# A change to a kernel

A Trainium2 kernel in Tile. Each change is traced through the code before it is run; then its result is given, and at the end why.

## The inputs

From the reference program:

~~~python
D_MODEL = 1024
BATCH = 1
SEQ = 512
DEPTH = 4
N_MIXERS = 4
N_A = (DEPTH + 3) // 4
N_B = (DEPTH + 2) // 4
N_C = (DEPTH + 1) // 4
N_D = DEPTH // 4
HEAD_DIM = 64
NORM_EPS = 1e-5
FFN_HIDDEN = ((8 * D_MODEL + 3 * 256 - 1) // (3 * 256)) * 256
RW_HEADS = D_MODEL // HEAD_DIM
RW_N = HEAD_DIM
RW_DECAY_LORA = 64
RW_AAA_LORA = 64
RW_GATE_LORA = 128
RW_GN_EPS = 64e-5
SW_Q_HEADS = 16
SW_KV_HEADS = 2
SW_GROUP = SW_Q_HEADS // SW_KV_HEADS
SW_WINDOW = 128
SW_BLOCK = 128
ROPE_THETA = 10000.0
SG_CHUNK = 128
SG_WIDTH = 2 * D_MODEL
SG_GROUPS = 16
SG_GROUP_DIM = SG_WIDTH // SG_GROUPS
GLA_HEADS = 4
GLA_DK = D_MODEL // 2
GLA_DV = D_MODEL
GLA_HK = GLA_DK // GLA_HEADS
GLA_HV = GLA_DV // GLA_HEADS
GLA_GATE_LORA = 16
GLA_TAU = 16.0
GLA_CHUNK = 64
kernel_name = 'hybrid_interleaved_rwkv7_swa_sgu_gla'
~~~

The reference program's inputs, by name, type and shape:

~~~text
x: float32 [1, 512, 1024]
positions: int32 [1, 512]
norm_mix: float32 [4, 1024]
norm_ffn: float32 [4, 1024]
ffn_w_in: float32 [4, 1024, 5632]
ffn_w_out: float32 [4, 2816, 1024]
norm_final: float32 [1024]
rw_mu: float32 [1, 6, 1024]
rw_w_rkv: float32 [1, 3, 1024, 1024]
rw_w0: float32 [1, 1024]
rw_w1: float32 [1, 1024, 64]
rw_w2: float32 [1, 64, 1024]
rw_a0: float32 [1, 1024]
rw_a1: float32 [1, 1024, 64]
rw_a2: float32 [1, 64, 1024]
rw_g1: float32 [1, 1024, 128]
rw_g2: float32 [1, 128, 1024]
rw_k_k: float32 [1, 1024]
rw_k_a: float32 [1, 1024]
rw_r_k: float32 [1, 16, 64]
rw_gn_g: float32 [1, 1024]
rw_gn_b: float32 [1, 1024]
rw_w_o: float32 [1, 1024, 1024]
sw_w_qkv: float32 [1, 1024, 1280]
sw_b_qkv: float32 [1, 1280]
sw_sinks: float32 [1, 16]
sw_w_o: float32 [1, 1024, 1024]
sw_b_o: float32 [1, 1024]
sg_w_in: float32 [1, 1024, 4096]
sg_b_in: float32 [1, 4096]
sg_ln_g: float32 [1, 2048]
sg_ln_b: float32 [1, 2048]
sg_w_s: float32 [1, 16, 128, 128]
sg_b_s: float32 [1, 16, 128]
sg_w_o: float32 [1, 2048, 1024]
sg_b_o: float32 [1, 1024]
gla_w_in: float32 [1, 1024, 3088]
gla_w_a2: float32 [1, 16, 512]
gla_b_a: float32 [1, 512]
gla_gn_g: float32 [1, 1024]
gla_w_o: float32 [1, 1024, 1024]
~~~

## The kernel

This version passes the check below. Parts that the changes do not touch are left out, as marked.

~~~python
import bisect
import math
import re
from contextlib import ExitStack
import concourse.bass as bass
import concourse.tile as tile
from concourse import mybir
F32 = mybir.dt.float32
F32R = mybir.dt.float32r
I32 = mybir.dt.int32
AF = mybir.ActivationFunctionType
ALU = mybir.AluOpType
AX = mybir.AxisListType
PSUM = bass.MemoryType.PSUM
P = 128
S = 512
D = 1024
KT = D // P
HID = 2816
HT = HID // P
NB = S // P
# ... lines 22 to 63 left out
        self.buf, self.dims, self.p0, self.lo, self.steps = buf, dims, p0, lo, steps
# ... lines 65 to 80 left out
        dims, p0, lo = [], self.p0, self.lo
# ... lines 82 to 91 left out
    def rearrange(self, pattern, **sizes):
        left, right = [[g.strip("()").split() for g in re.findall(r"\([^)]*\)|\S+", x)] for x in pattern.split("->")]
        at = {}
        for g, (n, s) in zip(left, self.dims):
            known = math.prod(sizes.get(w, 1) for w in g)
            for w in reversed(g):
                m = sizes[w] if w in sizes else n // known
                at[w] = (m, s)
                s *= m
        dims = []
        for g in right:
            n, s = at[g[-1]]
            for w in reversed(g[:-1]):
                assert at[w][0] == 1 or at[w][1] == n * s, pattern
                n *= at[w][0]
            dims.append((n, s))
        return self.derive(dims, lambda t: t.rearrange(pattern, **sizes))
# ... lines 109 to 159 left out
    def tile(self, shape, dtype, name):
        b = Buf(self, shape, dtype, name)
        self.bufs_made.append(b)
        dims, s = [], 1
        for n in reversed(shape[1:]):
            dims.insert(0, (n, s))
            s *= n
        return View(b, [(shape[0], 0)] + dims, 0, 0, ())
class Op:
    __slots__ = ("i", "eng", "call", "deps", "outs", "wait", "cost", "lat", "table", "bufs", "ready", "end", "done", "columns", "form", "turn")
# ... lines 170 to 174 left out
class Program:
# ... lines 176 to 181 left out
        self.tensor, self.vector, self.scalar = Engine(self, "PE", nc.tensor), Engine(self, "DVE", nc.vector), Engine(self, "ACT", nc.scalar)
        self.gpsimd, self.sync = Engine(self, "POOL", nc.gpsimd), Engine(self, "SP", nc.sync)
        self.cold, self.warm, self.fills, self.form = 0.0, None, 0, (P, P, 0, 0)
# ... lines 185 to 187 left out
    def add(self, eng, call, cost, lat):
# ... lines 189 to 201 left out
    def record(self, eng, what, args, kw):
# ... lines 203 to 219 left out
        for v, w in [(v, False) for v in reads] + [(v, True) for v in writes]:
# ... lines 221 to 225 left out
            p0, p1, lo, hi = v.box()
            keep = []
# ... lines 228 to 241 left out
        columns = sum(v.free() == 1 and v is not views[0] and n > 1 for v in views)
# ... lines 243 to 263 left out
    def run(self):
# ... lines 265 to 284 left out
        while order < n:
# ... lines 286 to 293 left out
            for e, lst in avail.items():
                cand, floor = None, None
                for _, i, op in lst:
# ... lines 297 to 314 left out
                    elif s < floor:
# ... lines 316 to 324 left out
            if e == "PE" and self.warm and op.ready > 0.0:
                now["PE"] = self.keep_warm(now["PE"], s, work)
                if now["PE"] > s or self.ahead_of_cold(now, s, op, work):
                    continue
            avail[e].remove((op.turn, i, op))
            if op.table and op.table != table and not (table and op.table in ALSO.get(table, ())):
                table = op.table
            cost = op.cost
# ... lines 333 to 339 stand in the diff
                if work.get(tick - 1, 0.0) < self.BUSY:
                    self.cold += cost
                    cost *= 2
                self.count(work, self.TICK, s, cost, op.columns)
            end = s + cost
            now[e] = end
            fin = end + op.lat
            if op.lat == 2000.0:
# ... lines 348 to 361 left out
            for o in op.outs:
                raw = o.deps[op]
                if o.eng == e and e == "PE" or o.eng == "":
                    t = end
                elif o.eng == e:
                    t = (fin if raw else end) if op.lat != 2000.0 else fin
                else:
                    t = fin if raw else (end + self.SEM if op.lat != 2000.0 else fin)
# ... lines 370 to 376 left out
    def keep_warm(self, now, s, work):
# ... lines 378 to 382 left out
        while True:
            c = 224.0 + (self.TURN if self.form[:2] != (P, P) else 0.0)
# ... lines 385 to 389 left out
            self.form = P, P, 0, 0
# ... lines 391 to 397 left out
    def ahead_of_cold(self, now, s, op, work):
# ... lines 399 to 410 left out
        for _ in range(n):
            cost = 224.0 + (self.TURN if self.form[:2] != (P, P) else 0.0)
            if work.get(int(t // self.TICK) - 1, 0.0) < self.BUSY:
                cost *= 2
            self.form = P, P, 0, 0
# ... lines 416 to 433 left out
        part = min(1.0, ((n + 1) * span - t) / cost)
# ... lines 435 to 444 left out
class K:
    def __init__(self, prog, d, es):
# ... lines 447 to 450 left out
        self.ps = self.pool("ps", 8, space=PSUM)
        nc, c = self.nc, self.const
        self.ident = c.tile([P, P], F32, name="ident")
# ... lines 454 to 456 left out
            t, i = self.ps.tile_pool.tile([P, S], F32, name="ps")[:, :P], self.ident.real()
# ... lines 458 to 472 left out
    def weight_pools(self, raw, part, es=None, **kw):
        self.wr = self.pool("wr", raw, es, **kw)
        self.wh = self.pool("wh", part, es, **kw)
        self.wl = self.pool("wl", part, es, **kw)
# ... lines 477 to 486 left out
    def load_cols(self):
        nc = self.nc
        vec = self.const.tile([P, 2 * P], F32, name="vec")
        for t in range(2):
            raw = self.sm.tile([P, P], F32, name="vraw")
# ... lines 492 to 499 left out
    def slot(self, dt=F32):
        return self.big.tile([P, S], dt, name="slot")
# ... lines 502 to 507 left out
    def bank(self):
        return self.ps.tile([P, S], F32, name="ps")
    def weights(self, view, nk, n, pool=False):
        nc = self.nc
        raw = self.wr.tile([P, 1024], F32, name="wraw")
        hi = self.wh.tile([P, 1024], F32R, name="whi")
        lo = self.wl.tile([P, 1024], F32R, name="wlo")
        m = nk * n
        dst = raw[:, :m]
        nc.sync.dma_start(dst if len(view.shape) == 2 else dst.rearrange("p (k n) -> p k n", k=nk), view)
        nc.scalar.copy(hi[:, :m], raw[:, :m])
        (nc.gpsimd if pool else nc.vector).tensor_sub(lo[:, :m], raw[:, :m], hi[:, :m])
        r = lambda t: t[:, :m].rearrange("p (k n) -> p k n", k=nk)
        return r(hi), r(lo)
    def split(self, src, hi, lo):
        self.nc.scalar.copy(hi, src)
        self.nc.vector.tensor_sub(lo, src, hi)
    def mm3(self, out, ah, al, bh, bl, start, stop):
        mm = self.nc.tensor.matmul
        mm(out, ah, bh, start=start, stop=False, skip_group_check=True)
        mm(out, ah, bl, start=False, stop=False, skip_group_check=True)
        mm(out, al, bh, start=False, stop=stop, skip_group_check=True)
    def gemm(self, w, x, evac, ncol=P):
        ps = self.bank()
        hi, lo = self.weights(w, KT, ncol)
# ... lines 533 to 539 left out
    def gemm_tok(self, w, c0, x, evac, late=False):
        ps = [self.bank() for _ in range(NB)]
        v = w.rearrange("(k p) n -> p k n", p=P)
        ks = self.order(x)
        runs = [ks[i:i + 2] for i in range(0, len(ks), 2)]
# ... lines 545 to 548 left out
        for run in runs:
            parts = [(r, self.weights(v[:, r[0]:r[0] + 2, c0:c0 + S], 2, S)) for r in run]
            for b in range(NB):
                t = slice(b * P, (b + 1) * P)
                for r, (hi, lo) in parts:
                    for j, k in enumerate(r):
                        xh, xl = x[k]
# ... lines 556 to 562 left out
    def finish(self, half, nh):
# ... lines 564 to 566 left out
        for b in bs:
            sq = self.slot()
# ... lines 569 to 575 left out
        for u in range(2):
# ... lines 577 to 584 left out
            for j in range(2):
# ... lines 586 to 593 left out
                xh, xl = self.nx[k]
# ... lines 595 to 597 left out
    def parts(self, ts):
        out = []
        for t in ts:
            n = t.shape[-1]
            hi, lo = self.pair()
# ... lines 603 to 628 left out
    def rcol(self, b0=0, b1=NB):
        nc = self.nc
        ms, col = [self.sm.tile([P, NB], F32, name=n)[:, :b1 - b0] for n in ("ms", "rcol")]
# ... lines 632 to 656 left out
    def rstd(self, ms=None):
        nc = self.nc
        if ms is None:
            col = self.rcol()
        else:
            col = self.sm.tile([P, NB], F32, name="rcol")
            self.rsqrt(col, ms)
        ps = self.bank()
# ... lines 665 to 682 left out
    def add_row(self, ap):
        for nh in range(2):
            row = self.row(ap[:, nh * S:(nh + 1) * S])
# ... lines 686 to 688 left out
    def ffn(self, i, g_next):
        nc, d = self.nc, self.d
        col = self.rcol()
# ... lines 692 to 696 left out
        for n, part in enumerate(PARTS):
# ... lines 698 to 711 left out
        at = {v: k for k, v in self.LEFT.items()}
# ... lines 713 to 720 left out
        for name, ps in self.seven(w, S, x, nsub, apart=last and self.kind == 'final'):
# ... lines 722 to 728 left out
    def seven(self, w, W, x, nsub=4, rows=False, apart=False):
# ... lines 730 to 732 left out
        def load(q):
            t = []
            for k, n in us:
                raw = self.wr.tile([P, 1024], F32, name="wraw")[:, :n * W]
# ... lines 737 to 739 left out
        def add(a, q):
            for (k, n), t in zip(us, a):
                nc.gpsimd.dma_start(t, w[q][:, k * W:(k + n) * W], accum_op=ALU.add)
        def mm(key, ps, raw, first, last):
            xs = x(key)
            for u, (k0, n) in enumerate(us):
                hi = self.wh.tile([P, 1024], F32R, name="whi")[:, :n * W]
                lo = self.wl.tile([P, 1024], F32R, name="wlo")[:, :n * W]
                self.split(raw[u], hi, lo)
                if rows:
                    for j in range(W // P):
                        for k in range(n):
                            xh, xl = xs[(k0 + k) // 2]
# ... lines 753 to 803 left out
    def hidden(self, w, W, x, col, neg, gs, kh):
        nc = self.nc
        got, gate = {}, {}
        def copy(ps):
            e = [self.slot()[:, :W] for _ in range(2)]
            for b in range(2):
                nc.scalar.copy(e[b], ps[b])
            return e
        def give(up, half):
# ... lines 813 to 815 left out
            for j0 in range(0, W // P, 2):
                ps = self.bank()
                n = min(2, W // P - j0)
                for j in range(n):
                    for b in range(2):
                        nc.tensor.transpose(ps[:, (j * 2 + b) * P:(j * 2 + b + 1) * P], up[b][:, (j0 + j) * P:(j0 + j + 1) * P], self.ident)
                t = self.more()[:, :n * 256]
                nc.scalar.copy(t, ps[:, :n * 256])
                gs.setdefault((kh, half), []).append(t)
        for name, ps in self.seven(w, W, x):
            if name in ('m1', 'm5'):
                got[name] = copy(ps)
            elif name == 'm2':
                gate[0] = got['m1']
                for b in range(2):
                    nc.vector.tensor_add(gate[0][b], ps[b], gate[0][b])
                    nc.scalar.activation(gate[0][b], gate[0][b], AF.Silu, scale=col[:, b:b + 1])
            elif name == 'm3':
# ... lines 834 to 836 left out
            elif name == 'm6':
# ... lines 838 to 840 left out
            elif name == 'm7':
                for b in range(2):
                    nc.vector.tensor_add(got['m5'][b], ps[b], got['m5'][b])
            else:
                gate[1] = [self.slot()[:, :W] for _ in range(2)]
                for b in range(2):
                    nc.scalar.activation(gate[1][b], ps[b], AF.Silu, scale=col[:, b + 2:b + 3])
                give(got['m5'], 1)
            yield
    def out_proj(self, w, x, last=True):
        for nh in range(2):
            c = slice(nh * S, nh * S + S)
# ... lines 853 to 857 left out
    def rope_tables(self):
# ... lines 859 to 868 left out
        for nm, off in (("cos", 0.25), ("sin", 0.0)):
            n = self.slot()
            nc.vector.tensor_scalar(n, ang, 0.15915494309189535, off, op0=ALU.mult, op1=ALU.add)
            nc.vector.tensor_scalar(n, n, magic, None, op0=ALU.add)
            nc.vector.tensor_scalar(n, n, magic, off, op0=ALU.subtract, op1=ALU.subtract)
            r = self.slot()
            nc.vector.scalar_tensor_tensor(r, n, -6.28125, ang, op0=ALU.mult, op1=ALU.add)
            nc.vector.scalar_tensor_tensor(r, n, -0.0019350051879882812, r, op0=ALU.mult, op1=ALU.add)
            nc.vector.scalar_tensor_tensor(r, n, -3.0199159819567e-07, r, op0=ALU.mult, op1=ALU.add)
# ... lines 878 to 882 left out
            nc.vector.tensor_scalar(sin[q * 32:(q + 1) * 32, :], sin[q * 32:(q + 1) * 32, :], -1.0, None, op0=ALU.mult)
        return cos, sin
    def rwkv(self, g, g_next, slots):
        nc, d = self.nc, self.d
        ex, inner, early, wide, tall = [ExitStack() for _ in range(5)]
        keepers = self.pool("rk", 16, ex)
        self.rw = self.pool("rw", 1, inner)
        one = lambda name, dt=F32, w=S: self.rw.tile([P, w], dt, name=name)
# ... lines 891 to 897 stand in the diff
        xq, tp = self.pool("xq", 8, tall), self.pool("tp", 3, tall)
        hn = self.h
        ms = self.token_squares()
        v = self.v = self.load_cols()
# ... lines 902 to 918 stand in the diff
            ps = self.bank()
# ... lines 920 to 925 stand in the diff
            nc.sync.dma_start(hn[k], d['x_t'][k * P:(k + 1) * P, :])
            nc.vector.scalar_tensor_tensor(hn[k], hn[k], g(k), rbc if k else near, op0=ALU.mult, op1=ALU.mult)
            b = xq.tile([P, S], F32, name="xx")
            nc.vector.tensor_sub(b[:, 1:], hn[k][:, :S - 1], hn[k][:, 1:])
            nc.vector.tensor_scalar(b[:, 0:1], hn[k][:, 0:1], -1.0, None, op0=ALU.mult)
            xx.append(b)
            hi, lo = self.weights(d['rw_w_k'][k * P:(k + 1) * P, :], 1, D)
            x = mixed(2, k)
            for n in range(KT):
                c = slice(n * P, (n + 1) * P)
                self.mm3(ps[n], hi[:, 0, c], lo[:, 0, c], *x, k == 0, k == KT - 1)
# ... lines 937 to 964 stand in the diff
        tall.close()
        cp = self.pool("cp", 1, early)
        mk = cp.tile([P, 7 * 64 + 1], F32, name="mk")
        nc.sync.dma_start(mk, d['rw_masks'])
        m = lambda j: mk[:, j * 64:(j + 1) * 64]
        self.mk = dict(prod=mk[:, :2 * P], low=(m(4), m(5)), b16=m(6), even=mk[:, 7 * 64:])
        ka1 = cp.tile([P, KT], F32, name="ka1")
        for p in range(KT):
            nc.vector.tensor_scalar(ka1[:, p:p + 1], v['rw_k_a'](p), -1.0, 1.0, op0=ALU.mult, op1=ALU.add)
# ... lines 974 to 978 left out
        self.pl["et"] = self.pl["mt"] = xp
        def ahead(n):
            cs = slice(n * 256, n * 256 + 256)
            wa, g2 = lp.tile([P, 256], F32, name="wa"), lp.tile([P, 256], F32, name="g2")
            nc.sync.dma_start(wa[:64], d['rw_w2'][0][:, cs])
            nc.sync.dma_start(wa[64:], d['rw_a2'][0][:, cs])
            nc.sync.dma_start(g2, d['rw_g2'][0][:, cs])
            half = slice((n % 2) * 256, (n % 2) * 256 + 256)
            sb = dict(n=n, pairs=(2 * n, 2 * n + 1), cs=cs, wa=wa, g2=g2, v=[vt[b][n // 2][:, half] for b in range(NB)])
            subs.append(sb)
            self.rwkv_prepare(sb, rf, kf, twa, keep, sel, rs, ka1)
# ... lines 990 to 994 left out
        def centre(t, m, ps):
            heads = lambda a: a.rearrange("p (h c) -> p h c", h=8)
            nc.scalar.copy(t, ps)
            nc.vector.tensor_reduce(m, heads(t), axis=AX.X, op=ALU.add)
            nc.vector.tensor_scalar(m, m, 1.0 / 64, None, op0=ALU.mult)
            nc.vector.tensor_sub(heads(t), heads(t), m.unsqueeze(2).to_broadcast([P, 8, 64]))
# ... lines 1001 to 1023 left out
    def rwkv_out_proj(self, oo, k0, k1):
        nc = self.nc
        W = 256
        for n in range(D // W):
            c = slice(n * W, (n + 1) * W)
            ps = [self.bank() for _ in range(2)]
            for k in range(k0, k1, 2):
                raw, hi, lo = self.part("et"), self.part("et", F32R), self.part("et", F32R)
                nc.sync.dma_start(raw.rearrange("p (k n) -> p k n", k=2), self.d['rw_w_o'][k * P:(k + 2) * P, c].rearrange("(k p) n -> p k n", p=P))
                nc.scalar.copy(hi, raw)
                nc.vector.tensor_sub(lo, raw, hi)
                for b in range(NB):
                    o, t = ps[b // 2][:, (b % 2) * W:(b % 2 + 1) * W], slice(b * P, (b + 1) * P)
                    for j in range(2):
                        r = slice(j * W, (j + 1) * W)
                        xh, xl = oo[k + j]
                        self.mm3(o, xh[:, t], xl[:, t], hi[:, r], lo[:, r], k + j == k0 and b % 2 == 0, k + j == k1 - 1)
            for b in range(NB):
                nc.vector.tensor_add(self.h[b][:, c], ps[b // 2][:, (b % 2) * W:(b % 2 + 1) * W], self.h[b][:, c])
    def part(self, name, dt=F32, w=S):
        p = self.pl[name]
        return p.tile([P, w], dt, name="slot" if p is self.big else name)
    def rwkv_prepare(self, sb, rf, kf, twa, keep, sel, rs, ka1):
        nc, v = self.nc, self.v
        C, G = 64, 2
        NC = S // C
        DEC = math.exp(-0.5)
        col = lambda j: slice(j * P, (j + 1) * P)
        sb['pend'] = pend = self.sm.tile([P, G, NC], F32, name="pend")
        sb['bonus'] = bonus = self.sm.tile([P, NB, G, 2], F32, name="bonus")
        sb['qk'], sb['kb'], sb['kn'] = [], [], []
        rs3 = rs.rearrange("p (b j) -> p b j", b=NB)
        ew = []
        for i, p in enumerate(sb['pairs']):
            sw, a = self.part("ew"), self.part("ew")
            ew.append((sw, a))
            for t, q, nm in ((sw, slice(0, 64), 'rw_w0'), (a, slice(64, P), 'rw_a0')):
                ps = self.bank()
                nc.tensor.matmul(ps, sb['wa'][q, col(i)], twa[q], start=True, stop=True)
                nc.scalar.activation(t, ps, AF.Sigmoid, bias=v[nm](p))
        for i, p in enumerate(sb['pairs']):
# ... lines 1065 to 1072 left out
            e, ei, kk, wide, kn = [self.part("et") for _ in range(5)]
            nc.vector.tensor_tensor_scan(sw, keep, sw, 0.0, op0=ALU.mult, op1=ALU.add)
            nc.scalar.activation(e, sw, AF.Exp, scale=-DEC)
            nc.scalar.activation(ei, sw, AF.Exp, scale=DEC)
            nc.scalar.copy(wide.rearrange("p (b h d) -> p b h d", b=NB, h=2), rs3[:, :, 2 * p:2 * p + 2].unsqueeze(3).to_broadcast([P, NB, 2, 64]))
            nc.vector.tensor_copy(pend[:, i, :], self.blocks(e, NC)[:, :, C - 1])
            ps = self.bank()
            for b in range(NB):
                nc.tensor.transpose(ps[:, col(b)], wide[:, col(b)], self.ident)
            nc.vector.scalar_tensor_tensor(kk, kf[p], v['rw_k_k'](p), ps, op0=ALU.mult, op1=ALU.mult)
            for c in range(2):
                nc.vector.tensor_mul(mid(qk, c)[:, :, 1:], nat(kk)[:, :, c, 1:], nat(e)[:, :, c, :C - 1])
                nc.vector.tensor_copy(mid(qk, c)[:, :, 0], nat(kk)[:, :, c, 0])
            nc.scalar.activation(kn, a, AF.Identity, scale=v['rw_k_a'](p), bias=ka1[:, p:p + 1])
            nc.vector.tensor_mul(a, a, ei)
            nc.vector.scalar_tensor_tensor(inner(kb), nat(kk), -1.0, nat(a), op0=ALU.mult, op1=ALU.mult)
            nc.vector.tensor_mul(kn, kn, kf[p])
            nc.vector.tensor_mul(outer(kb), nat(kn), nat(ei))
            nc.vector.scalar_tensor_tensor(kn, rf[p], v['rw_r_k'](p), kn, op0=ALU.mult, op1=ALU.mult)
            nc.vector.tensor_mul(outer(qk), nat(rf[p]), nat(e))
# ... lines 1093 to 1105 stand in the diff
        if hf == 0:
            sb['pr'] = self.part("pr" if sb['n'] % 2 else "pa", w=8 * S)
        for i in range(2):
            ps = [self.bank(), self.bank()]
            for c in range(4):
                t = slice((hf * 4 + c) * P, (hf * 4 + c + 1) * P)
                for h in range(2):
                    q = slice(h * 64, (h + 1) * 64)
                    qk = sb['qk'][i].rearrange("p (b x c) -> p b x c", b=NB, x=4)[q, hf * 2 + c // 2, c % 2:c % 2 + 3:2, :]
                    nc.tensor.matmul(ps[h][:, c * P:(c + 1) * P], sb['kb'][i][q, t], qk, start=c == 0, stop=True, skip_group_check=True)
            for h in range(2):
                j = hf * 4 + i * 2 + h
                nc.vector.tensor_mul(two(sb['pr'][:, j * S:(j + 1) * S]), two(ps[h]), mk['prod'].unsqueeze(1).to_broadcast([P, 2, 2 * P]))
    def rwkv_inverse(self, sb):
        nc, mk = self.nc, self.mk
        col = lambda j: slice(j * P, (j + 1) * P)
        zx, n, tt = [self.part("et") for _ in range(3)]
        nc.sync.dma_start(tt[:, :256], self.d['rw_eye'])
        z = sb['pr']
        zc = z.rearrange("p (u t) -> p t u", u=16)
        for k in range(4):
            r, o = slice(k * 32, k * 32 + 32), k % 2 * 32 + (P if k < 2 else 64)
            nc.scalar.copy(zx[r].rearrange("p (t x u) -> p x t u", t=16, x=2), zc[r, o:o + 32, :].rearrange("p (x t) u -> p x t u", x=2))
# ... lines 1129 to 1131 left out
        nc.vector.scalar_tensor_tensor(n3, nb[:, :, 0, :], mk['even'], nb[:, :, 1, :], op0=ALU.mult, op1=ALU.add)
        for i in range(0, 16, 2):
            if i:
                w = n[:, :2 * i * i].rearrange("p (c j m) -> p c j m", c=2, j=i)
                nc.vector.tensor_mul(w, n3[:, i:i + 2, :i].unsqueeze(2).to_broadcast([P, 2, i, i]), t3[:, :i, :i].unsqueeze(1).to_broadcast([P, 2, i, i]))
                nc.vector.tensor_reduce(t3[:, :i, i:i + 2].rearrange("p j c -> p c j"), w, axis=AX.X, op=ALU.add)
            nc.vector.scalar_tensor_tensor(t3[:, :i + 1, i + 1], t3[:, :i + 1, i], n3[:, i + 1, i:i + 1], t3[:, :i + 1, i + 1], op0=ALU.mult, op1=ALU.add)
        nc.scalar.copy(zx.rearrange("p (j b i) -> p j b i", j=16, b=2), t3.unsqueeze(2).to_broadcast([P, 16, 2, 16]))
# ... lines 1140 to 1143 left out
        halves = [(slice(0, 64), j) for j in range(8)], [(slice(64, P), j) for j in range(8)]
        blocks = [x for pair in zip(*halves) for x in pair]
        part = lambda t, r, j: t[r, j * 64:(j + 1) * 64]
        sb['inv'] = []
        for k in range(2):
# ... lines 1149 to 1152 left out
            for lv in range(2):
                ps = self.bank()
                for r, j in blocks:
                    nc.tensor.matmul(part(ps, r, j), part(t0 if lv == 0 else u, r, j), self.ident[r, r], start=True, stop=True)
                if lv == 0:
                    nc.scalar.copy(u, ps)
                else:
                    t0 = self.part("mt")
                    nc.scalar.copy(t0, ps)
# ... lines 1162 to 1173 left out
    def rwkv_direct(self, sb):
        nc = self.nc
        for i in range(2):
            ps = [self.bank() for _ in range(2)]
            kt, tp = self.part("mt"), self.bank()
            for b in range(NB):
                nc.tensor.transpose(tp[:, b * P:(b + 1) * P], sb['qk'][i][:, b * 256 + 64:b * 256 + 192], self.ident)
            nc.scalar.copy(kt, tp)
            for bb in range(2):
                for b in range(2):
                    for h in range(2):
                        for c, ru in ((0, slice(64, P)), (1, slice(0, 64))):
# ... lines 1186 to 1191 left out
    def rwkv_chain(self, sb, tg):
        nc, mk = self.nc, self.mk
        C, G, W = 64, 2, 256
        col = lambda j: slice(j * P, (j + 1) * P)
        hc = lambda i, h: slice(i * P + h * 64, i * P + (h + 1) * 64)
        mm = lambda *a, **k: nc.tensor.matmul(*a, skip_group_check=True, **k)
        lo, hi = slice(0, 64), slice(64, P)
        halves = (lo, hi), (hi, lo)
        heads = [(i, h) for i in range(G) for h in range(2)]
# ... lines 1201 to 1203 left out
        nc.vector.tensor_mul(bm, sb['bonus'].rearrange("p b g h -> p b (g h)"), self.vm[:, :, n * 4:n * 4 + 4])
# ... lines 1205 to 1260 left out
    def rwkv_out(self, sb, ys, tg):
        nc = self.nc
        H, W = 8, 256
        hd = lambda t: t.rearrange("p (h c) -> p h c", h=H)
        bc = lambda t, n=H: t.unsqueeze(2).to_broadcast([P, n, 64])
        N = len(ys) * H
        var, rs = [self.sm.tile([P, 2 * H], F32, name=n)[:, :N] for n in ("gvar", "grs8")]
        for k, (hf, y) in enumerate(ys):
            sq = self.part("out")
# ... lines 1270 to 1273 left out
        for k, (hf, y) in enumerate(ys):
            nc.vector.tensor_mul(hd(y), hd(y), bc(rs[:, k * H:(k + 1) * H]))
            bv = self.part("out")
            for j in range(2):
                b = hf * 2 + j
                for i in range(4):
                    nc.scalar.activation(bv[:, j * W + i * 64:j * W + i * 64 + 64], sb['v'][b][:, i * 64:i * 64 + 64], AF.Identity,
                                         scale=sb['bonus'][:, b, i // 2, i % 2:i % 2 + 1], bias=sb['bm'][:, b, i:i + 1])
# ... lines 1282 to 1295 left out
    def row(self, ap, n=S):
# ... lines 1297 to 1301 left out
    def swa(self, g_next):
# ... lines 1303 to 1308 left out
        after, past = [self.lay.tile([P, P], F32, name=m) for m in ("after", "past")]
# ... lines 1310 to 1313 left out
        _, rbc = self.rstd()
# ... lines 1315 to 1337 left out
        ps = self.bank()
# ... lines 1339 to 1354 left out
    def attend(self, kv, b, q, kd, vt, vd, sink, masks, gs):
        nc = self.nc
        lo = 0 if b else 1
        after, past = [masks[m].unsqueeze(1).to_broadcast([P, n, P]) for m, n in (('after', 2), ('past', 4))]
        t = slice(b * P, (b + 1) * P)
        pr = [self.slot() for _ in range(2)]
# ... lines 1361 to 1364 left out
        for j in range(2):
            ps = [self.bank().rearrange("p (i k c) -> p i k c", i=2, k=2) for _ in range(2)]
            for i in range(2):
                for par in range(2):
                    hs = slice(par * 64, (par + 1) * 64)
# ... lines 1370 to 1404 left out
    def sgu(self, g_next):
        nc, d, v = self.nc, self.d, self.v
        W2 = 2048
        x, raw, made = self.nx, self.xq, {}
# ... lines 1409 to 1414 left out
        at = {v: k for k, v in self.LEFT.items()}
# ... lines 1416 to 1418 left out
        col, rbc = self.rstd()
# ... lines 1420 to 1438 left out
        for c in range(4):
            wr = self.slot()
            nc.sync.dma_start(self.blocks(wr), d['sg_w_s'][0, c * 4:c * 4 + 4].rearrange("g t s -> t g s"))
            ps = self.bank()
            for j in range(4):
                nc.tensor.transpose(ps[:, j * P:(j + 1) * P], wr[:, j * P:(j + 1) * P], self.ident)
# ... lines 1445 to 1449 left out
        rs = self.lay.tile([P, NB], F32, name="lrs")
        nc.vector.tensor_scalar(var, mv[:, :, 1], EPS, None, op0=ALU.add)
        self.rsqrt(rs, var)
        shift = self.lay.tile([P, NB], F32, name="shift")
        nc.vector.scalar_tensor_tensor(shift, mv[:, :, 0], -1.0, rs, op0=ALU.mult, op1=ALU.mult)
        for c in range(4):
            for b in range(NB):
                o = vt[b][c]
                if b >= 2:
                    nc.scalar.activation(o, o, AF.Identity, scale=rs[:, b:b + 1], bias=shift[:, b:b + 1])
                else:
                    nc.vector.tensor_scalar(o, o, mv[:, b, 0:1], rs[:, b:b + 1], op0=ALU.subtract, op1=ALU.mult)
        shared = {}
        def gate(g, ys):
            u, sv = self.slot(), self.slot()
            def ev(ps):
                nc.vector.tensor_mul(u, ps, rbc)
                nc.scalar.activation(u, u, AF.Gelu, bias=v['sg_b_u'](g))
            self.gemm(d['sg_w_u'][g], x, ev)
            if g % 4 == 0:
# ... lines 1470 to 1473 left out
                nc.scalar.copy(rows, ps)
                shared['row'] = bs, rows, tbs
            bs, rows, tbs = shared['row']
            gs = slice((g % 4) * P, (g % 4 + 1) * P)
# ... lines 1478 to 1481 left out
            nc.vector.scalar_tensor_tensor(tb, rows[:, gs], v['sg_ln_b'](g), bs[:, gs], op0=ALU.mult, op1=ALU.add)
            nc.vector.scalar_tensor_tensor(self.blocks(sv), self.blocks(ps), v['sg_ln_g'](g), tb.unsqueeze(1).to_broadcast([P, NB, P]),
                                           op0=ALU.mult, op1=ALU.add)
            kh, j = g % 8 // 4, g % 4
            for half in range(2):
                t = slice(half * 256, half * 256 + 256)
# ... lines 1488 to 1508 left out
    def chunk_keep(self, C):
        keep = self.slot()
        self.nc.vector.memset(keep, 1.0)
        self.nc.vector.memset(self.blocks(keep, S // C)[:, :, 0:1], 0.0)
        return keep
    def gla(self, g_next):
        nc, d, v = self.nc, self.d, self.v
        H, DV, C = 4, 256, 64
        NC = S // C
# ... lines 1518 to 1525 stand in the diff
        whole[1][1] = x('x22')
        whole[1][0] = self.parts(raw[0, 1])
        col, rbc = self.rstd()
        rbq, rbk = self.slot(), self.slot()
        nc.vector.tensor_scalar(rbq, rbc, 128.0 ** -0.5, None, op0=ALU.mult)
        nc.vector.tensor_scalar(rbk, rbc, -1.0, None, op0=ALU.mult)
        neg = self.sm.tile([P, NB], F32, name="ncol")
# ... lines 1533 to 1560 stand in the diff
                    nc.scalar.activation(t[:, c], ps[:, c], AF.Abs, bias=v['gla_b_a'](hd))
                nc.scalar.activation(t, t, AF.Exp, scale=-1.0)
                nc.scalar.activation(t, t, AF.Ln, bias=1.0)
                nc.vector.tensor_sub(z, z, t)
                nc.vector.tensor_tensor_scan(t, keep, z, 0.0, op0=ALU.mult, op1=ALU.add)
                nc.scalar.activation(eb, t, AF.Exp, scale=1.0 / 16)
                nc.scalar.activation(ei, t, AF.Exp, scale=-1.0 / 16)
                nc.vector.tensor_copy(dc[:, u, :], self.blocks(eb, NC)[:, :, C - 1])
                d2 = twos(dc[:, u, :])
# ... lines 1570 to 1580 left out
            def att(half):
                u = pr * 2 + half
                chunk = lambda t, c: t.rearrange("p (j c t) -> p j c t", j=NB, c=2)[:, :, c, :]
                near = (q0, q1)[half]
                nc.scalar.copy(chunk(q[u], 0), chunk(near, 0))
                nc.vector.tensor_mul(chunk(q[u], 1), chunk(near, 1), two[half][2].unsqueeze(2).to_broadcast([P, NB, C]))
                ps = self.bank()
                for b in range(NB):
                    t_ = slice(b * P, (b + 1) * P)
# ... lines 1590 to 1595 left out
                for b in range(NB):
                    nc.tensor.transpose(ps[:, b * P:(b + 1) * P], ks[:, b * P:(b + 1) * P], self.ident)
                nc.scalar.copy(kt[u], ps)
            for name, ps in self.seven(d['gla_w_qk'][pr], 256, x, rows=True):
                if name == 'm1':
                    nc.scalar.copy(q0, ps)
                elif name == 'm2':
                    nc.vector.tensor_add(q0, ps, q0)
                    nc.vector.tensor_mul(q0, q0, two[0][0])
                elif name == 'm5':
                    nc.scalar.copy(kh[1], ps)
                elif name == 'm3':
                    nc.vector.tensor_add(kh[0], ps, kh[1])
                elif name == 'm4':
# ... lines 1610 to 1619 left out
        todo = [s for pr in range(2) for s in [scores(pr)] * 7]
        for _ in range(LEAD):
            next(todo.pop(0))
        for name, ps in self.seven(d['gla_w_vg'][0], S, x):
            for b in range(2):
                new = {'m1': [(b, 0)], 'm5': [(b, 1), (b + 2, 1)], 'm4': [(b + 2, 0)]}.get(name, [])
                for t, c in new:
                    vt[t][c] = self.slot()
                    nc.scalar.activation(vt[t][c], ps[b], AF.Identity, scale=scale(t, c))
                if not new:
                    t, c = {'m2': (b, 0), 'm3': (b, 1), 'm6': (b, 1), 'm7': (b + 2, 1)}[name]
                    nc.vector.scalar_tensor_tensor(vt[t][c], ps[b], scale(t, c), vt[t][c], op0=ALU.mult, op1=ALU.add)
            for _ in range(min(RATE, len(todo))):
                next(todo.pop(0))
# ... lines 1634 to 1660 left out
        part = lambda ts, hd, b: ts[hd // 2 * 2 + b // 2][:, (hd % 2 * 2 + b % 2) * P:][:, :P]
        def attend(b):
            po = [self.bank(), self.bank()]
            ss, rs = self.sm.tile([P, H], F32, name="ss"), self.sm.tile([P, H], F32, name="grs")
            new = [self.slot(), self.slot()] if b < NB - 1 else None
            for hd in range(H):
# ... lines 1667 to 1681 left out
                sq = self.slot()
# ... lines 1683 to 1714 left out
    def to_features(self, y, oo, b):
        ps = self.bank()
        for j in range(4):
            self.nc.tensor.transpose(ps[:, j * P:(j + 1) * P], y[:, j * P:(j + 1) * P], self.ident)
        for j in range(4):
            self.split(ps[:, j * P:(j + 1) * P], oo[j][0][:, b * P:(b + 1) * P], oo[j][1][:, b * P:(b + 1) * P])
    def store(self):
        nc = self.nc
        for bs in ((0, 1), (2,), (3,)):
            col = self.rcol(bs[0], bs[-1] + 1)
            for j, b in enumerate(bs):
                l, r = self.h[b][:, :S], self.h[b][:, S:]
                nc.vector.scalar_tensor_tensor(l, l, col[:, j:j + 1], self.g[0], op0=ALU.mult, op1=ALU.mult)
                nc.scalar.activation(r, r, AF.Identity, scale=col[:, j:j + 1])
                nc.sync.dma_start(self.d['out'][b * P:(b + 1) * P, :], self.h[b])
def consts():
    import numpy as np
    i = np.arange(P)
    freq = (10000.0 ** (-2.0 * (i % 32) / 64)).astype(np.float32).reshape(P, 1)
    s, t = i[:, None], i[None, :]
    s6, t6 = s % 64, t % 64
    even, odd = np.where(t < 64, s6 <= t6, s6 < t6), np.where(t < 64, s6 < t6, s6 <= t6)
# ... lines 1737 to 1739 left out
    masks = np.concatenate([m.astype(np.float32) for m in masks], axis=1)
    f = np.arange(256)
    eye = np.broadcast_to((f // 16 == f % 16).astype(np.float32), (P, 256)).copy()
    return {'rw_masks': masks, 'rw_eye': eye, 'rope_freq': freq}
def vec_rows():
    n = dict(norm_mix=32, rw_mu=48, norm_ffn=32, sw_b_qkv=10, sg_b_u=16, gla_b_a=4, sg_ln_g=16, sg_ln_b=16)
# ... lines 1746 to 1753 left out
def arrays(inputs):
    import numpy as np
    a = {n: np.ascontiguousarray(inputs[n]) for n in _INS}
    a.update(consts())
    def groups(w, n=P):
        k, m = w.shape
        return np.ascontiguousarray(w.reshape(k // P, P, m // n, n).transpose(2, 1, 0, 3)).reshape(m // n, P, k // P * n)
    a['x_t'] = np.ascontiguousarray(a['x'][0].T)
    a['x'] = a['x'][0]
    a['norm_final'] = a['norm_final'].reshape(1, D)
    vecs = np.zeros((2 * P, P), np.float32)
    for n, (r, m) in vec_rows().items():
        src = inputs['sg_b_in'][:, :2048] if n == 'sg_b_u' else inputs[n]
        vecs[r:r + m] = np.asarray(src).reshape(m, P)
    a['vecs'] = vecs
    def quarters(w, rows, cols, W):
        n = rows[1] - rows[0]
        t = [w[r:r + n, c:c + W].reshape(n // P, P, W).transpose(1, 0, 2).reshape(P, -1) for c in cols for r in rows]
        return np.stack(t)
    w_in, w_out = a.pop('ffn_w_in'), a.pop('ffn_w_out')
    starts = [sum(WIDTHS[:j]) for j in range(7)]
    block = lambda w, j: quarters(w, (0, D // 2), (starts[j], HID + starts[j]), WIDTHS[j])
    a['ffn_w_a'] = np.stack([np.stack([block(w, j) for j in range(4)]) for w in w_in])
    a['ffn_w_b'] = np.stack([np.stack([block(w, j) for j in (4, 5)]) for w in w_in])
    part = lambda w, p: quarters(w, (starts[p[0]], starts[p[1]]), (0, S), S)
    a['ffn_o_a'] = np.stack([np.stack([part(w, p) for p in PARTS[1:]]) for w in w_out])
    a['ffn_o_b'] = np.stack([part(w, PARTS[0]) for w in w_out])
    rkv = a.pop('rw_w_rkv')[0]
# ... lines 1782 to 1787 stand in the diff
    a['sw_w_o'] = quarters(a['sw_w_o'], (0, D // 2), (0, S), S)
    w = a.pop('sg_w_in')[0]
    top = (0, D // 2)
    a['sg_w_u'] = groups(w[:, :2048])
    a['sg_w_v'] = np.stack([quarters(w, top, (c, c + S), S) for c in (2048, 3072)])
    a['sg_w_o'] = np.stack([quarters(a['sg_w_o'][r:r + D], top, (0, S), S) for r in (0, D)])
    w = a.pop('gla_w_in')[0]
    half = (0, D // 2)
    a['gla_w_qk'] = np.stack([quarters(w, half, (p * 256, 512 + p * 256), 256) for p in range(2)])
    a['gla_w_vg'] = np.stack([quarters(w, half, (c, c + S), S) for c in (1024, 2048)])
    a['gla_w_o'] = quarters(a['gla_w_o'], half, (0, S), S)
    a['gla_w_al'] = groups(w[:, 3072:], 16)[0]
# ... lines 1800 to 1811 left out
def trace(prog, d, es, stages):
    k = K(prog, d, es)
    k.h = k.eight()
    g_mix = lambda i: (lambda j: k.v['norm_mix'](i * KT + j))
    g_ffn = lambda i: (lambda j: k.v['norm_ffn'](i * KT + j))
    for n, st in enumerate(stages):
# ... lines 1818 to 1822 left out
        if nxt is None:
            g = [k.row(d['norm_final'][:, c * S:(c + 1) * S]) for c in range(2)]
# ... lines 1825 to 1828 left out
        elif st[1] == 0:
# ... lines 1830 to 1833 left out
_INS = ['x', 'positions', 'norm_mix', 'norm_ffn', 'ffn_w_in', 'ffn_w_out', 'norm_final',
        'rw_mu', 'rw_w_rkv', 'rw_w0', 'rw_w1', 'rw_w2', 'rw_a0', 'rw_a1', 'rw_a2', 'rw_g1', 'rw_g2',
        'rw_k_k', 'rw_k_a', 'rw_r_k', 'rw_gn_g', 'rw_gn_b', 'rw_w_o',
        'sw_w_qkv', 'sw_b_qkv', 'sw_sinks', 'sw_w_o', 'sw_b_o',
        'sg_w_in', 'sg_b_in', 'sg_ln_g', 'sg_ln_b', 'sg_w_s', 'sg_b_s', 'sg_w_o', 'sg_b_o',
        'gla_w_in', 'gla_w_a2', 'gla_b_a', 'gla_gn_g', 'gla_w_o']
STAGES = [('mix', 0), ('ffn', 0), ('mix', 1), ('ffn', 1), ('mix', 2), ('ffn', 2), ('mix', 3), ('ffn', 3)]
def kernel(**inputs):
    import numpy as np
# ... lines 1843 to 1851 left out
    return r.results[0]["out"].reshape(1, S, D)
~~~

## The check

Each version is built for the chip and then run in the instruction-level simulator with its race detector on. The run must end, and the outputs must be finite and agree with the reference within bounds. A version can fail by a data race, a semaphore race, a deadlock, NaN or inf, wrong values, a read of memory that it has not written, or a refusal by the build. The simulator fills memory that was never written with NaN and refuses most reads of bytes that still belong to an earlier tile. Tile gives a tile its slot at its first write; tiles of one tag take their slots in the order in which the code first writes them, while other ready work may be reordered; a deadlock over slots is found when the kernel is built.

## Change 1, to the kernel above

~~~diff
--- before.py
+++ after.py
@@ -333,7 +333,7 @@
             if e == "PE":
                 if op.form[:2] != self.form[:2]:
                     cost += self.TURN
-                elif op.form[0] == 64 and op.form[2] != self.form[2] or op.form[1] == 64 and op.form[3] != self.form[3]:
+                elif op.form[0] <= 64 and op.form[2] != self.form[2] or op.form[1] <= 64 and op.form[3] != self.form[3]:
                     cost *= 0.5
                 self.form = op.form
                 tick = int(s // self.TICK)
@@ -891,7 +891,7 @@
         vt = [[one(f"v{b}{c}") for c in range(2)] for b in range(NB)]
         twa, tg = one("twa"), one("tg")
         lp = self.pool("lp", 2, inner)
-        keep, sel, rs = one("keep"), one("sel", w=30), one("kkrs", w=NB * 16)
+        keep, sel, rs = one("keep"), one("sel", w=70), one("kkrs", w=NB * 16)
         vm = self.vm = one("vm", w=NB * 16).rearrange("p (b h) -> p b h", b=NB)
         self.weight_pools(3, 2, wide, side="right")
         self.big = xp = self.pool("xp", 24, wide, side="right")
@@ -902,17 +902,17 @@
         nc.vector.memset(keep, 1.0)
         nc.vector.memset(self.blocks(keep, S // 64)[:, :, 0:1], 0.0)
         nc.vector.memset(sel, 0.0)
-        nc.vector.memset(sel[:64, 14:15], 1.0)
-        nc.vector.memset(sel[64:, 15:16], 1.0)
-        selr = one("selr", F32R, 30)
-        nc.vector.tensor_copy(selr, sel)
+        nc.vector.memset(sel[:64, 6:7], 1.0)
+        nc.vector.memset(sel[64:, 7:8], 1.0)
         near, rbc = self.rstd(ms)
         xx = []
+        def blend(c, k):
+            t = tp.tile([P, S], F32, name="t")
+            nc.vector.scalar_tensor_tensor(t, xx[k], v['rw_mu'](c * KT + k), hn[k], op0=ALU.mult, op1=ALU.add)
+            return t
         def mixed(c, k):
-            t = tp.tile([P, S], F32, name="t")
             x = xp.tile([P, S], F32R, name="slot"), xp.tile([P, S], F32R, name="slot")
-            nc.vector.scalar_tensor_tensor(t, xx[k], v['rw_mu'](c * KT + k), hn[k], op0=ALU.mult, op1=ALU.add)
-            self.split(t, *x)
+            self.split(blend(c, k), *x)
             return x
         def lora(c, w, m, out, f):
             hi, lo = self.weights(w, KT, m)
@@ -920,6 +920,16 @@
             for k in range(KT):
                 self.mm3(ps[:m], hi[:, k, :], lo[:, k, :], *mixed(c, k), k == 0, k == KT - 1)
             nc.scalar.activation(out, ps[:m], f)
+        def twin():
+            w = self.wr.tile([P, 1024], F32, name="wraw")
+            nc.sync.dma_start(w, d['rw_wa1'])
+            ps = self.bank()
+            for k in range(KT):
+                for c in range(2):
+                    q = slice(c * 64, c * 64 + 64)
+                    nc.tensor.matmul(ps[q], w[:, k * P:][:, q], blend(1 + 3 * c, k), start=k == 0, stop=k == KT - 1, skip_group_check=True)
+            nc.scalar.activation(twa[:64], ps[:64], AF.Tanh)
+            nc.scalar.activation(twa[64:], ps[64:], AF.Identity)
         rf, kf = [[keepers.tile([P, S], F32, name="rk") for _ in range(KT)] for _ in range(2)]
         ps = [self.bank() for _ in range(KT)]
         for k in range(KT):
@@ -937,28 +947,27 @@
         for n in range(KT):
             nc.scalar.copy(kf[n], ps[n])
         heads = self.bank()
-        for n in range(KT):
-            sq, part = tp.tile([P, S], F32, name="t"), (xp.tile([P, S], F32R, name="slot"), xp.tile([P, S], F32R, name="slot"))
-            nc.scalar.activation(sq, kf[n], AF.Square, scale=v['rw_k_k'](n))
-            self.split(sq, *part)
-            for j in range(2):
-                nc.tensor.matmul(heads[:16], selr[:, 14 - 2 * n:30 - 2 * n], part[j], start=n + j == 0, stop=n + j == KT)
+        for n in range(KT // 2):
+            for c in range(2):
+                sq = tp.tile([P, S], F32, name="t")
+                nc.scalar.activation(sq, kf[n + 4 * c], AF.Square, scale=v['rw_k_k'](n + 4 * c))
+                nc.tensor.matmul(heads[c * 64:c * 64 + 8], sel[:, 6 - 2 * n:14 - 2 * n], sq, start=n == 0, stop=n == KT // 2 - 1, skip_group_check=True)
         x = [mixed(0, k) for k in range(KT)]
         for n in range(KT):
             self.gemm(d['rw_w_r'][n], x, lambda ps: nc.scalar.copy(rf[n], ps))
             if n == 1:
                 hs = tp.tile([P, S], F32, name="t")
-                nc.scalar.copy(hs[:16], heads[:16])
                 ps = self.bank()
-                for b in range(NB):
-                    nc.tensor.transpose(ps[:, b * 16:(b + 1) * 16], hs[:16, b * P:(b + 1) * P], self.ident[:16, :16])
+                for c in range(2):
+                    q = slice(c * 64, c * 64 + 8)
+                    nc.scalar.copy(hs[q], heads[q])
+                    for b in range(NB):
+                        nc.tensor.transpose(ps[:, b * 16 + c * 8:b * 16 + c * 8 + 8], hs[q, b * P:(b + 1) * P], self.ident[q, q])
                 hc = self.sm.tile([P, NB * 16], F32, name="kkss")
                 nc.vector.tensor_scalar(hc, ps[:, :NB * 16], 1e-24, None, op0=ALU.max)
                 self.rsqrt(rs, hc)
-            if n == 0:
-                lora(1, d['rw_w1'], 64, twa[:64], AF.Tanh)
-            if n == 2:
-                lora(4, d['rw_a1'], 64, twa[64:], AF.Identity)
+            if n == 1:
+                twin()
             if n == 4:
                 lora(5, d['rw_g1'], P, tg, AF.Sigmoid)
         x = [mixed(3, k) for k in range(KT)]
@@ -1093,13 +1102,13 @@
             sb['kn'].append(kn)
         ps = self.bank()
         for i in range(G):
-            nc.tensor.matmul(ps[:4], sel[:, 14 - 2 * i:18 - 2 * i], sb['kn'][i], start=i == 0, stop=i == G - 1)
+            nc.tensor.matmul(ps[i * 64:i * 64 + 64], sel[:, 6:], sb['kn'][i], start=True, stop=True)
         row = self.part("et")
-        nc.scalar.copy(row[:4], ps[:4])
+        nc.scalar.copy(row, ps)
         ps = self.bank()
         for b in range(NB):
-            nc.tensor.transpose(ps[:, b * 4:b * 4 + 4], row[:4, col(b)], self.ident[:4, :4])
-        nc.vector.tensor_copy(bonus.rearrange("p b g h -> p (b g h)"), ps[:, :16])
+            nc.tensor.transpose(ps[:, col(b)], row[:, col(b)], self.ident)
+        nc.vector.tensor_copy(bonus, ps.rearrange("p (b g h) -> p b g h", b=NB, g=G)[:, :, :, :2])
     def rwkv_products(self, sb, hf):
         nc, mk = self.nc, self.mk
         two = lambda t: t.rearrange("p (b c) -> p b c", b=2)
@@ -1518,8 +1527,11 @@
         x = self.operand()
         mask = self.chunk_mask(P, False, "glm")
         keep = self.chunk_keep(C)
-        wa = self.slot()[:16, :]
-        nc.sync.dma_start(wa, d['gla_w_a2'][0])
+        wa = self.slot()
+        for c in range(2):
+            nc.sync.dma_start(wa[c * 64:c * 64 + 16], d['gla_w_a2'][0])
+        wl = self.slot()
+        nc.sync.dma_start(wl[:, :KT * 16], d['gla_w_al'])
         gn = [self.row(d['gla_gn_g'][:, c * S:(c + 1) * S]) for c in range(2)]
         raw = self.xq
         whole = [[x('x11') if not nh else x('x12') for nh in range(2)], [None, None]]
@@ -1533,28 +1545,30 @@
         nc.vector.tensor_scalar(neg, col, -1.0, None, op0=ALU.mult)
         scale = lambda t, c: (neg if c else col)[:, t:t + 1]
         self.begin(g_next)
-        al = self.slot()[:16, :]
-        hi, lo = self.weights(d['gla_w_al'], KT, 16)
+        al = self.slot()
         ps = self.bank()
+        for k in range(KT):
+            for half in range(2):
+                x2 = raw[k // 4, half][k % 4 // 2][:, k % 2 * 256:][:, :256]
+                nc.tensor.matmul(ps[half * 64:half * 64 + 16, :256], wl[:, k * 16:k * 16 + 16], x2, start=k == 0, stop=k == KT - 1, skip_group_check=True)
         for half in range(2):
-            for k in range(KT):
-                xh, xl = whole[half][k // 4][k % 4 // 2]
-                t = slice(k % 2 * 256, k % 2 * 256 + 256)
-                self.mm3(ps[:16, half * 256:half * 256 + 256], hi[:, k, :], lo[:, k, :], xh[:, t], xl[:, t], half + k == 0, k == KT - 1)
-        nc.vector.tensor_mul(al, ps[:16], rbc[:16])
+            r = slice(half * 64, half * 64 + 16)
+            nc.vector.tensor_mul(al[r, :256], ps[r, :256], rbc[r, half * 256:half * 256 + 256])
         q, at, kt = [], [], []
         dc = self.lay.tile([P, H, NC], F32, name="dc")
         twos = lambda t: t.rearrange("p (j c) -> p j c", c=2)
         def scores(pr):
             two, kh = [], []
+            decay = [self.bank(), self.bank()]
+            for i in range(2):
+                hd, c = pr * 2 + i, slice(i * 256, i * 256 + 256)
+                for half in range(2):
+                    r = slice(half * 64, half * 64 + 16)
+                    nc.tensor.matmul(decay[half][:, c], wa[r, hd * P:(hd + 1) * P], al[r, :256], start=i == 0, stop=True, skip_group_check=True)
             for half in range(2):
                 u = pr * 2 + half
                 t, z, eb, ei = [self.slot() for _ in range(4)]
-                ps = self.bank()
-                for i in range(2):
-                    hd, c = pr * 2 + i, slice(i * 256, i * 256 + 256)
-                    nc.tensor.matmul(ps[:, c], wa[:, hd * P:(hd + 1) * P], al[:, half * 256:half * 256 + 256], start=i == 0, stop=True,
-                                     skip_group_check=True)
+                ps = decay[half]
                 for i in range(2):
                     hd, c = pr * 2 + i, slice(i * 256, i * 256 + 256)
                     nc.vector.tensor_scalar(z[:, c], ps[:, c], v['gla_b_a'](hd), 0.0, op0=ALU.add, op1=ALU.min)
@@ -1782,6 +1796,7 @@
     a['rw_w_r'], a['rw_w_k'], a['rw_w_v'] = groups(rkv[0]), np.ascontiguousarray(rkv[1]), np.ascontiguousarray(rkv[2])
     for n, m in (('rw_w1', 64), ('rw_a1', 64), ('rw_g1', P)):
         a[n] = groups(a[n][0], m)[0]
+    a['rw_wa1'] = np.concatenate([a.pop(n).reshape(P, KT, 64) for n in ('rw_w1', 'rw_a1')], axis=2).reshape(P, KT * P)
     a['sw_w_qkv'] = groups(a['sw_w_qkv'][0])
     for n in ('rw_w_o', 'sw_w_o', 'sg_w_o', 'gla_w_o'):
         a[n] = a[n][0]
~~~

### Trace

1. The hunks, in order.
- Cost model: `<= 64` replaces `== 64`, which alters only the modelled PE cost.
- `sel` widens from 30 to 70 columns in pool `rw`.
- The ones in `sel` move to columns 6 and 7. `selr` goes, and `blend` is split out of `mixed` (tag `t`, pool `tp`, 3 slots).
- New `twin()`: one `wraw` tile, one bank, fp32 matmuls into partitions 0:64 and 64:128, two activations into `twa`.
- `heads`: two groups at partitions 0:8 and 64:72. Eight transposes go into one bank from `hs[0:8]` and `hs[64:72]`. `twin()` runs at n == 1.
- `rwkv_prepare`: the bonus matmuls write 64 partitions each, followed by full transposes and a strided copy into `bonus`.
- `gla`: `wa` is loaded twice (rows 0:16 and 64:80), and a new slot `wl` is added.
- `gla`: `al` is built in two partition ranges from `raw`, and two `decay` banks are taken per `scores`.
- Host: `rw_wa1` is concatenated from `rw_w1` and `rw_a1`.

2. Cost model and space. The cost edit changes the issue order chosen by `Program.run` and no operand. `sel` grows by 160 bytes per partition and `selr` frees 128. The slot count of `big` in `gla` is left out, so the extra slot `wl` cannot be summed.

3. `twin()`. Does the layout match?
- `groups(w, 64)[0]` is [P, KT*64] with index k*64+j. After the concatenation, column k*128+j holds w1 for j<64 and a1 for j≥64.
- `w[:, k * P:][:, q]` gives columns 0:64 at k=0, c=0 and 960:1024 at k=7, c=1.
- The blend indices `1 + 3 * c` are 1 and 4, as in the removed `lora` calls.
- Both groups carry `start` at k=0 in one bank. The Trainium skill, "PSUM — Partial Sum Buffer", states that the cleared region is the bank times the quadrants written. Group 0 covers quadrants 0 and 1, group 1 covers quadrants 2 and 3, so neither clears the other's bits.
- Both operands span rows 0:128, so these are column tiles of one row tile.
- `twa` is written fully before `rwkv_prepare` reads it. Each `t` tile is freed by its own matmul, and `hs` is finished before the blends need its slot.
- The lines that declare DRAM inputs are left out.

4. `heads` values. Does each head land where `rs` expects it?
- n=0: `sel[:, 6:14]` has its ones in output rows 0 and 1. n=3: `sel[:, 0:8]` has them in rows 6 and 7.
- With c=0, `kf[n]` gives heads 2n and 2n+1 at partitions 2n and 2n+1. With c=1, `kf[n+4]` gives heads 8+2n and 9+2n at partitions 64+2n and 65+2n.
- The groups sit in quadrants 0 and 2, each with its own `start` at n=0.
- The transposes write columns `b*16 + c*8` to `+8`. For b=0 these are 0:8 and 8:16, for b=3 they are 48:56 and 56:64. All 64 columns read by `ps[:, :NB * 16]` are written, in head order, so the arithmetic holds.

5. The same transposes, as accesses.
- For c=0 the operands are `hs[0:8, ...]` and `self.ident[0:8, 0:8]`, which start at partition 0. For c=1 they are `hs[64:72, ...]` and `self.ident[64:72, 64:72]`, which start at partition 64.
- The row tile follows the operands' start partition, so c=0 runs on the row tile at 0 and c=1 on the row tile at 64.
- The output is `ps[:, ...]` in both cases: all 128 partitions of the single bank from `ps = self.bank()`. Before the change all four transposes used rows 0:16, one row tile.
- Question: does anything order the last c=0 transpose (columns 48:56) against the first c=1 transpose (columns 8:16)?
- The columns are disjoint, so there is no data dependency between them. The c=1 transposes wait only on `nc.scalar.copy(hs[q], heads[q])` for c=1. That copy waits on the `heads` matmuls and on no c=0 transpose.
- Tile gives two TensorE instructions queue order only.
- The Trainium skill, "PSUM — Partial Sum Buffer", states that different row tiles may not write one bank at the same time and that software must synchronize them. It reports collisions in one bank and quadrant at four or more fp32 columns, and these transposes write eight.
- The Trainium skill, "TensorE: Matmul & The Clock Gate", states that matmuls start and end in program order but overlap across row groups. Queue order therefore does not keep the two writes apart.
- The dependency rules in `record` are partly left out.
- On the printed lines, two row tiles write one bank and all four quadrants with no wait between them. This is a PSUM bank conflict.

6. Bonus.
- `sel[:, 6:]` is 64 columns wide, with ones in its columns 0 and 1 and zeros from the memset elsewhere.
- `ps[0:64]` and `ps[64:128]` are fully written from full-row operands, so `copy(row, ps)` reads only written bytes.
- After the transposes, column b*128 + g*64 + h holds pair g, head h. The view `p b g h` has h=64, and `[:, :, :, :2]` has shape [P,4,2,2], equal to `bonus`.

7. `gla`, `al`.
- k=0 reads `raw[0, half][0][:, 0:256]`, k=3 reads `raw[0, half][1][:, 256:512]`, and k=7 reads `raw[1, half][1][:, 256:512]`. The key order (k-half, token half) agrees with `whole[1][0] = self.parts(raw[0, 1])`.
- The lines that write `self.xq`, and that may sum into it in place, are left out.
- The outputs at 0:16 and 64:80 are in quadrants 0 and 2 and come from full-row operands.
- In `tensor_mul` one input is in PSUM and one in SBUF, both starting at the same partition, which is legal.
- Only `al[r, :256]` is read afterwards, and exactly that range is written.

8. `decay`.
- half=0 runs on row tile 0 into `decay[0]`, and half=1 runs on row tile 64 into `decay[1]`. Each row tile has its own bank, so the conflict of step 5 does not arise here.
- At i=0 `start` clears the bank's bits. At i=1 the matmul overwrites columns 256:512, where the bits are clear.
- `wa` is read only at rows 0:16 and 64:80, both loaded by DMA.
- Two banks are now held together while `seven` holds its own. The bank count of `seven` is left out, so no deadlock can be shown.

9. Weighing. The values trace correctly in every hunk. The points left open rest on omitted lines: the contents of `self.xq`, the input declarations and the slot pressure. The one fault that the printed lines show is in step 5, which is met early in layer 0, ahead of anything in `gla`. It follows from the missing ordering and not from a particular timing. The forecast is a failure by PSUM bank conflict between the two groups of transposes into `ps`.

Verdict before the run: it fails with a data race (chance of passing: 25 in 100).

### Result

The version failed with a data race.

~~~text
PsumBankConflict: PSUM bank conflict (core 0): PE WRITE(ps_751) and the earlier PE WRITE(ps_751) both use PSUM bank 6, partitions 0-31, and nothing orders them: the earlier instruction is PE instruction #320 and engine PE is only synchronized with PE instructions through #291. PSUM collision: two Tensor Engine matmuls from different row tiles (stationary operands at SBUF partitions 0 and 64, tiling mode 32x128) write the same PSUM bank quadrant (partitions 0-127 and 0-127) without ordering. The PE array runs different row tiles of one tiling mode concurrently; on trn2 this is NRT error 1004 (PSUM_COLLISION) at 4 or more fp32 columns per matmul and silently wrong sums at 1-2 columns.
Prior Instruction I-781 :  PE Matmult out=[dt.float32@ps_751_set+48:[[512, 128], [1, 8]]] in=[dt.float32@ident_101_set:[[128, 8], [1, 8]], dt.float32@t_746_set+384:[[512, 8], [1, 128]]] start_tensor_calc=True stop_tensor_calc=True is_transpose=True tile_size=(32, 128) tile_position=(0, 0) 
Current Instruction I-782 :  PE Matmult wait:S[Activation_49]>=56 out=[dt.float32@ps_751_set+8:[[512, 128], [1, 8]]] in=[dt.float32@ident_101_set+8256:[[128, 8], [1, 8]], dt.float32@t_746_set+32768:[[512, 8], [1, 128]]] start_tensor_calc=True stop_tensor_calc=True is_transpose=True tile_size=(32, 128) tile_position=(64, 0) 
~~~

## Trying a fix

Step 5 found this fault: I-781 is the last c=0 transpose (columns 48:56 of ps_751, operands at partition 0) and I-782 the first c=1 transpose (offset 8, partition 64). Both write bank 6. A repair must separate the row tiles' banks, as `decay` already does.

~~~diff
--- before.py
+++ after.py
@@ -958,12 +958,13 @@
             if n == 1:
                 hs = tp.tile([P, S], F32, name="t")
-                ps = self.bank()
+                hc = self.sm.tile([P, NB * 16], F32, name="kkss")
+                hc4 = hc.rearrange("p (b c h) -> p b c h", b=NB, c=2)
                 for c in range(2):
                     q = slice(c * 64, c * 64 + 8)
+                    ps = self.bank()
                     nc.scalar.copy(hs[q], heads[q])
                     for b in range(NB):
-                        nc.tensor.transpose(ps[:, b * 16 + c * 8:b * 16 + c * 8 + 8], hs[q, b * P:(b + 1) * P], self.ident[q, q])
-                hc = self.sm.tile([P, NB * 16], F32, name="kkss")
-                nc.vector.tensor_scalar(hc, ps[:, :NB * 16], 1e-24, None, op0=ALU.max)
+                        nc.tensor.transpose(ps[:, b * 8:(b + 1) * 8], hs[q, b * P:(b + 1) * P], self.ident[q, q])
+                    nc.vector.tensor_scalar(hc4[:, :, c, :], ps[:, :NB * 8].rearrange("p (b h) -> p b h", b=NB), 1e-24, None, op0=ALU.max)
                 self.rsqrt(rs, hc)
             if n == 1:
~~~

Each row tile now writes its own bank, and the two maxima fill columns b*16 + c*8 + h of `hc`, the same head order as before. All 32 columns read from each bank are written. One more bank is taken beside `heads`, and each is freed by its own maximum, so eight banks should suffice. The chief risk is a hidden later fault, above all what `raw` holds in `gla`, which rests on omitted lines. A pass is more likely than not. Chance of passing: 77 in 100.

The patched version passed the check.

The pass confirms that separate banks for the two row tiles remove the conflict, with `hc` still in head order; the patched version was not run on a chip. The patch cures the fault and adds no wait between the two groups of transposes, so they may still overlap. It gives up one more bank and a second `tensor_scalar`. The try's sentence that a repair must separate the row tiles' banks is too strict: a wait between the two groups, or operands that keep both groups on one row tile, would serve too. The printed lines show no other place to mend. The hunks in `gla` passed only together with the rest.

## Why change 1 failed

The rule stands in the message and in the page cited in step 5: different row tiles of one tiling mode may not write one bank quadrant at once, and software must synchronize them. The earlier kernel was protected because all four transposes read `hs[:16]` and so used one row tile.

A chip would be harmed too where the two writes overlap: that page reports error 1004 from four fp32 columns up, and these write eight (not run on a chip).

The trace in hindsight. Step 5 decided it, and it named the exact pair of transposes before the run.

Step 5 rested partly on the left-out rules in `record`; the message shows that no wait on PE was added between the pair. The doubts in steps 2, 3, 7 and 8 (slots of `big`, the input declarations, the contents of `self.xq`, the banks held beside `seven`) rested on left-out lines. The patched version keeps those hunks unchanged, so they are settled for the simulator check only. The trace named no second fault, and the run of the patched version showed none.

To carry over. When a change moves the SBUF operands of matmuls or PE transposes to a new start partition, list the row tile and the PSUM bank of each one. Two row tiles of one tiling mode that write one bank and quadrant need a wait or an explicit drain, separate banks or quadrants, or operands moved to one common row tile, even when their columns are disjoint.
